# A change to a kernel

A Trainium2 kernel in raw Bass for eight cores. Each change is traced through the code before it is run; then its result is given, and at the end why.

## The inputs

From the reference program:

~~~python
D_MODEL = 1024
BATCH = 1
SEQ = 512
DEPTH = 2
CHUNK = 64
N_MEM = 256
N_MIXERS = 4
EPS = 1e-6
ROPE_THETA = 10000.0
A_EXPAND = 128
A_HEADS = D_MODEL // A_EXPAND
A_KDIM = A_EXPAND
A_VDIM = D_MODEL // A_HEADS
A_WIDTH = A_HEADS * A_KDIM
B_KERNEL = 31
B_WIDTH = D_MODEL
C_HEAD_DIM = 64
C_Q_HEADS = D_MODEL // C_HEAD_DIM
C_GROUP = 8
C_KV_HEADS = C_Q_HEADS // C_GROUP
C_WINDOW = 128
C_WINDOW_CHUNKS = C_WINDOW // CHUNK
C_Q_WIDTH = C_Q_HEADS * C_HEAD_DIM
C_KV_WIDTH = C_KV_HEADS * C_HEAD_DIM
D_HEAD_DIM = 64
D_HEADS = D_MODEL // D_HEAD_DIM
D_WIDTH = D_HEADS * D_HEAD_DIM
D_QBLOCK = 128
X_HEADS = 4
X_HEAD_DIM = 128
X_WIDTH = X_HEADS * X_HEAD_DIM
MIX_WIDTH = D_MODEL
OUT_IN = MIX_WIDTH + X_WIDTH
A_IN = 4 * A_WIDTH + X_WIDTH
B_IN = 2 * B_WIDTH + X_WIDTH
C_IN = C_Q_WIDTH + 2 * C_KV_WIDTH + X_WIDTH
D_IN = 3 * D_WIDTH + D_HEADS + X_WIDTH
FFN_HIDDEN = -(-8 * D_MODEL // (3 * 256)) * 256
kernel_name = "hybrid_interleaved_streaming_trunk"
~~~

The reference program's inputs, by name, type and shape, before any split over the cores:

~~~text
x: float32 [1, 512, 1024]
mem: float32 [1, 256, 1024]
positions: int32 [1, 512]
norm_mix_g: float32 [2, 1024]
norm_ffn_g: float32 [2, 1024]
w_out: float32 [2, 1536, 1024]
xattn_w_kv: float32 [2, 1024, 1024]
ffn_w_gu: float32 [2, 1024, 5632]
ffn_w_down: float32 [2, 2816, 1024]
mem_norm_g: float32 [1024]
final_norm_g: float32 [1024]
a_w_in: float32 [1, 1024, 4608]
a_b_in: float32 [1, 4608]
a_lb_table: float32 [3, 1024]
a_onorm_g: float32 [1, 128]
b_w_in: float32 [1, 1024, 2560]
b_b_in: float32 [1, 2560]
b_dw_w: float32 [1, 31, 1024]
b_dw_b: float32 [1, 1024]
b_ln_g: float32 [1, 1024]
b_ln_b: float32 [1, 1024]
c_w_in: float32 [0, 1024, 1792]
c_b_in: float32 [0, 1792]
c_sinks: float32 [0, 16]
d_w_in: float32 [0, 1024, 3600]
d_b_in: float32 [0, 3600]
~~~

## The kernel

This version passes the check below. Parts that the changes do not touch are left out, as marked.

~~~python
from contextlib import ExitStack
import numpy as np
import concourse.bass as bass
from concourse import mybir
F32 = mybir.dt.float32
F32R = mybir.dt.float32r
U32 = mybir.dt.uint32
ALU = mybir.AluOpType
ACT = mybir.ActivationFunctionType
AX_X = mybir.AxisListType.X
NCORES = 8
P = 128
EPS = 1e-6
S, D, M = 512, 1024, 256
OWN = S // NCORES
KT = D // P
XH = 4
XW = XH * P
MT = M // P
NH = D // P
FH = 2816
NB = FH // 256
TAPS = 31
NLB = 3
TILES = 4
PRIOR = (TILES - 1) * P
LEVELS = 8
XSCALE = float(P) ** -0.5
BLK = 512
CHUNK = 4 * BLK
STAGES = (("i", 4), ("q", 4), ("fz", 4), ("xq0", 2), ("kv0", 4), ("g", 4), ("keys1a", 1), ("out0", 6), ("keys1b", 1),
          ("gu0", 2 * NB), ("down0", NB), ("vals1", 2), ("conv", 6), ("xq1", 2), ("conv3", 2), ("out1", 6), ("gu1", 2 * NB),
          ("down1", NB))
NCH = sum(n for _, n in STAGES)
STORED = {}
for _name, _n in STAGES:
    STORED[_name] = sum(n for _, n in STAGES[:[name for name, _ in STAGES].index(_name)])
USES = [(name, n, STORED[name]) for name, n in STAGES]
USES[[name for name, _ in STAGES].index("vals1")] = ("vals1a", 1, STORED["vals1"])
USES.insert([name for name, _, _ in USES].index("out1"), ("vals1b", 1, STORED["vals1"] + 1))
_names = [name for name, _, _ in USES]
_at, _to = _names.index("conv3"), _names.index("xq1")
USES.insert(_to, USES.pop(_at))
FIRST, STORE = {}, []
# ... lines 45 to 52 stand in the diff
    RAW, (RAW + 1, RAW + 2, RAW + 3), (RAW + 4, RAW + 5), RAW + 6, RAW + 7, RAW + 8, RAW + 10)
VALUE_SLOT = RAW + 9
AT_VALUE = FIRST["xq0"]
AT_STATE = FIRST["g"] + 1
AT_OUT = FIRST["gu0"] + 3
AT_REST = FIRST["gu0"] + 9
ROWS_END = FIRST["conv"] + 2
AT_ROW0 = FIRST["conv"] + 21
AT_BIAS = FIRST["conv"] + 17
AT_MEM = FIRST["conv"] + 23
AT_ROW2 = FIRST["conv"] + 20
AT_ROW1 = FIRST["conv"] + 22
AT_KEY = FIRST["conv"] + 26
ADDED = {AT_VALUE: VALUE_SLOT, AT_STATE: MIX_SLOT, AT_STATE + 1: ROW_SLOTS[0], AT_STATE + 2: ROW_SLOTS[1], AT_OUT: ROW_SLOTS[2],
         AT_REST: REST_SLOT, AT_ROW0: ROW_SLOTS[0], AT_BIAS: BIAS_SLOT, AT_MEM: MEM_SLOTS[0], AT_MEM + 1: MEM_SLOTS[1],
         AT_ROW2: ROW_SLOTS[2], AT_ROW1: ROW_SLOTS[1], AT_KEY: KEY_SLOT}
FETCHES = list(range(NCH))
FETCHES.insert(FIRST["conv"] + 2, FETCHES.pop(FIRST["vals1b"]))
SLOT, _held = [None] * NCH, list(range(RAW))
for _n in FETCHES:
    if _n == FIRST["out1"]:
        _held.append(SLOT[FIRST["vals1b"]])
    if _n in ADDED:
        _slot = ADDED[_n]
    else:
        _slot = _held.pop(0)
        while _slot == MIX_SLOT or _slot == VALUE_SLOT and _n > FIRST["out0"] + 1 or _slot in ROW_SLOTS and ROWS_END <= _n < AT_ROW0:
            _slot = _held.pop(0)
    if _n != FIRST["vals1b"]:
        _held.append(_slot)
    SLOT[_n] = _slot
# ... lines 84 to 89 stand in the diff
COL, NCOL = {}, 0
for _name, _n in (("mix0", KT), ("mix1", KT), ("ffn0", KT), ("ffn1", KT), ("mem", KT), ("fz", NH), ("q", NH), ("xq0", XH),
                  ("xq1", XH), ("lb", NLB * NH), ("a_on", 1), ("lng", KT), ("lnb", KT), ("dwb", KT), ("dw", TAPS * KT),
                  ("valid", TILES)):
    COL[_name] = NCOL
    NCOL += _n
MAIN, MEM0, FFN0, MIX1, FFN1, FINAL = 0, 4, 6, 7, 8, 9
GAIN = ["mix0"] * TILES + ["mem"] * MT + ["ffn0", "mix1", "ffn1"]
OUT_ORDER = [4, 5, 0, 1, 2, 3]
TAP_CUT = 16
SUMS = (0, 2, 1, 3, 5, 4, 6, 7)
SUMMED = {r: i + 1 for i, r in enumerate(SUMS)}
MEAN_STEPS = ((0, 6), (6, 7), (7, 8))
def build():
    nc = bass.Bass("TRN2", target_bir_lowering=False, dynamic_dma_scratch_size=1024)
    dram = lambda name, shape, kind="ExternalInput": nc.dram_tensor(name, shape, F32, kind=kind).ap()
    weights = dram("weights", [NCH, P, CHUNK])
    xw = dram("xw", [TILES, P, D])
    mem = dram("mem", [MT, P, D])
    cst_in = dram("cst", [P, NCOL])
    rows_in = dram("rows", [1, 5 * D])
    out = dram("out", [OWN, D], "ExternalOutput")
    with ExitStack() as ctx:
        where = [nc.sbuf_base + (-nc.sbuf_base) % 64]
        def place(name, shape, dt=F32, at=None):
            size = 4
            for n in shape[1:]:
                size *= n
            if at is None:
                at = where[0]
                where[0] += size + (-size) % 32
            return nc.alloc_sbuf_tensor_at(name, shape, dt, offset=at)
        def sem(name):
            return ctx.enter_context(nc.semaphore(name))
        ident = place("ident", [P, P])
        fold = place("fold", [P, P])
        at_mask = where[0]
        mask = place("mask", [P, LEVELS - 1, P // 2])
        dw_rows = place("dw_rows", [P, KT, TAPS], at=at_mask)
        cst = place("cst_sb", [P, NCOL])
        small = place("small", [P, 160])
        at_xg = where[0]
        xg = place("xg", [P, 2, BLK])
        at_bias = where[0]
        bias_rows = place("bias_rows", [P, 2 * D])
        at_memH = where[0]
        memH = place("memH", [P, KT, M], F32R)
        at_memL = where[0]
        memL = place("memL", [P, KT, M], F32R)
        at_keys = where[0]
        keysT = place("keysT", [P, XH, M])
        vals = place("vals", [P, MT, XW])
        x = place("x", [P, D])
        at_raw = where[0]
        raw = place("raw", [P, RAW, CHUNK])
        wL = place("wL", [P, RAW, CHUNK], F32R, at=at_raw)
        wH = place("wH", [P, HI, CHUNK], F32R)
        at_hn = where[0]
        hnH = place("hnH", [P, TILES, KT, P], F32R)
        hnL = place("hnL", [P, TILES, KT, P], F32R)
        at_v = where[0]
        v = place("v", [P, TILES, D])
        at_f = where[0]
        fm = place("fm", [P, NH, P])
        at_k = where[0]
        kb = place("kb", [P, NH, P])
        at_q = where[0]
        qb = place("qb", [P, NH, P])
        at_sig = where[0]
        mrow = place("mrow", [P, MT, D])
        sig = place("sig", [P, 2, TILES * P], at=at_sig)
        at_mix = where[0]
        nkd = place("nkd", [P, 2, PRIOR], at=at_mix)
        kdT = place("kdT", [P, 2, PRIOR], at=at_mix + 3072)
        run = place("run", [P, 2, PRIOR + 8], at=at_mix + 6144)
# ... lines 165 to 189 left out
        actH = place("actH", [P, 2 * NB, P], F32R, at=at_hn)
        actL = place("actL", [P, 2 * NB, P], F32R, at=at_hn + 11 * KB)
# ... lines 192 to 206 left out
        raw_slots, lo_slots = [raw[:, i, :] for i in range(RAW)], [wL[:, i, :] for i in range(RAW)]
# ... lines 208 to 217 left out
        act1 = place("act1", [P, 2 * NB, P], F32R, at=at_hn)
# ... lines 219 to 228 left out
        n_sq, n_ms, n_root, n_scaled, n_tr, n_gain, n_hi, n_lo = (sem("n_" + n) for n in (
            "sq", "ms", "root", "scaled", "tr", "gain", "hi", "lo"))
# ... lines 231 to 241 left out
        o_acc, o_sq, o_ms, o_root, o_gated, o_tr, o_hi, o_lo = (sem("o_" + n) for n in (
            "acc", "sq", "ms", "root", "gated", "tr", "hi", "lo"))
# ... lines 244 to 246 left out
        c_glu, c_sig, c_u, c_tr, c_ub, c_prod_pool, c_prod_dve, c_prod_act, c_sum, c_done = (sem("c_" + n) for n in (
            "glu", "sig", "u", "tr", "ub", "prod_pool", "prod_dve", "prod_act", "sum", "done"))
        ln_sum, ln_cent, ln_sq, ln_part, ln_scaled, ln_var, ln_ms, ln_root, ln_norm, ln_silu, ln_hi, ln_lo = (sem("ln_" + n) for n in (
            "sum", "cent", "sq", "part", "scaled", "var", "ms", "root", "norm", "silu", "hi", "lo"))
# ... lines 251 to 258 left out
        CONV = [FIRST["conv"], FIRST["conv"] + 2, FIRST["conv"] + 4, FIRST["conv3"]]
# ... lines 260 to 301 left out
        def row_window(r, w):
            u = ub[:, r, OWN - TAPS + 1 + w.start:]
            return bass.AP(tensor=u.tensor, offset=u.offset, ap=[list(u.ap[0]), [1, OWN], [1, w.stop - w.start]])
# ... lines 305 to 307 left out
        def part(n, b):
            w = slice(b * BLK, (b + 1) * BLK)
            return wH[:, PLACE[n] % HI, w], lo_slots[SLOT[n]][:, w]
        def whole(n, b):
            return raw_slots[SLOT[n]][:, b * BLK:(b + 1) * BLK]
        def stat_tile(n, b):
            w = slice(b * P, (b + 1) * P)
            return wH[:, PLACE[n] % HI, w], lo_slots[SLOT[n]][:, w]
# ... lines 316 to 318 left out
        def _(sp):
# ... lines 320 to 353 left out
            for n in FETCHES[2:]:
# ... lines 355 to 363 left out
                if n == FIRST["down1"]:
# ... lines 365 to 371 left out
        def _(pool):
# ... lines 373 to 408 left out
            pool.wait_ge(lo_ready, PLACE[FIRST["i"] + 3] + 1)
# ... lines 410 to 420 left out
        def _(act):
            A = nc.scalar.activation
            def hi(n):
                i = PLACE[n]
                act.wait_ge(landed[SLOT[n]], 16 * HELD[n])
                if i >= HI:
                    act.wait_ge(chunk_done, SPLIT[i - HI] + 1)
                A(wH[:, i % HI, :], raw_slots[SLOT[n]], ACT.Copy).then_inc(hi_ready, 1)
            def ahead(n):
                if n in PLACE and PLACE[n] + AHEAD < len(SPLIT):
                    hi(SPLIT[PLACE[n] + AHEAD])
# ... lines 432 to 477 left out
            hi(0)
            square(1)
            root(1)
            hi(1)
# ... lines 482 to 487 left out
            hi(2)
# ... lines 489 to 520 left out
                    if h >= 2:
                        act.wait_ge(kd_done, h - 1)
                    A(sig[:, h % 2, :], ps[:, h % 2, :], ACT.Sigmoid, bias=c1("fz", h)).then_inc(z_sig, 1)
                    if h == 0:
                        query(1)
                    if h:
                        decay_copy(h - 1)
            for c in range(2):
                ahead(FIRST["xq0"] + c)
                if c == 0:
                    decay_copy(NH - 1)
            act.wait_ge(st_acc, NH)
            A(state[:, :, :], heads(2), ACT.Copy).then_inc(st_done, 1)
            act.wait_ge(chunk_done, FIRST["xq0"] + 2)
            A(xqrow[:, :], ps[:, 0, :], ACT.Copy).then_inc(xq_row, 1)
            for c in range(4):
                ahead(FIRST["kv0"] + c)
                if c == 0:
                    act.wait_ge(xq_tr, 1)
                    for h in range(XH):
                        A(xqT[:, h, :], ps[:, 1, h * P:(h + 1) * P], ACT.Identity, bias=c1("xq0", h)).then_inc(xq_done, 1)
                if c < 2:
                    keys_copy(FIRST["kv0"] + c, c, c)
                if c == 3:
                    values_copy(FIRST["kv0"] + 3)
                if c == 2:
                    softmax_exp(0, P)
            for c in range(4):
                ahead(FIRST["g"] + c)
                if c == 0:
                    act.wait_ge(pt_tr, 1)
                    A(probT[:, :, :, :], ps[:, 2:4, :], ACT.Copy).then_inc(pt_copy, 1)
                if c == 1:
                    act.wait_ge(xo_acc, 1)
                    A(mixH[:, KT:, :], ps[:, 4, :].rearrange("p (h t) -> p h t", t=P), ACT.Copy).then_inc(xo_hi, 1)
                if c == 2:
                    act.wait_ge(g_row, 1)
                    A(gate[:, 0:BLK], gate[:, 0:BLK], ACT.Silu).then_inc(g_done, 1)
                if c == 3:
                    act.wait_ge(o_acc, 1)
                    A(junk[:, :], ps[:, 2:4, :], ACT.Square).then_inc(o_sq, 1)
                    table_for(ACT.Sqrt)
                    act.wait_ge(o_ms, 1)
                    A(sm(ORT, 0, NH), sm(OMS, 0, NH), ACT.Sqrt).then_inc(o_root, 1)
            table_for(ACT.Silu)
            act.wait_ge(g_row, 2)
            A(gate[:, BLK:D], gate[:, BLK:D], ACT.Silu).then_inc(g_done, 1)
            ahead(FIRST["keys1a"])
            keys_copy(FIRST["keys1a"], 0, 5)
            for half in range(2):
                act.wait_ge(o_tr, half + 1)
                A(mixH[:, 4 * half:4 * half + 4, :], ps[:, 6 + half, :].rearrange("p (h t) -> p h t", t=P), ACT.Copy,
                  scale=c1("a_on")).then_inc(o_hi, 1)
            for c in range(5):
                ahead(FIRST["out0"] + c)
            def hidden_hi(j):
                act.wait_ge(act_tr[0], j + 1)
                A(actH[:, 2 * j:2 * j + 2, :], ps[:, 4 + j % 2, 0:256].rearrange("p (k t) -> p k t", t=P),
                  ACT.Copy).then_inc(act_hi[0], 1)
            norm_hi(FFN0)
            ahead(FIRST["keys1b"] - 1)
            ahead(FIRST["keys1b"])
            keys_copy(FIRST["keys1b"], 1, 5)
            square(FFN0)
            ahead(FIRST["gu0"])
            root(FFN0)
            act.wait_ge(n_root, FFN0 + 1)
            for j in range(NB):
                if j:
                    ahead(FIRST["gu0"] + 2 * j)
                ahead(FIRST["gu0"] + 2 * j + 1)
                act.wait_ge(chunk_done, FIRST["gu0"] + 2 * j + 2)
                if j >= 2:
                    act.wait_ge(h_done[0], j - 1)
                A(silu0[:, j % 2, :], ps[:, j % 4, 0:256], ACT.Silu, scale=sm(RT, FFN0)).then_inc(h_silu[0], 1)
# ... lines 596 to 613 stand in the diff
                A(ub[:, 2 * j:2 * j + 2, :], ps[:, 4 + j % 2, 0:256].rearrange("p (k t) -> p k t", t=P), ACT.Copy).then_inc(c_ub, 1)
            def unit_sigmoid(j):
                if j == 0:
                    table_for(ACT.Sigmoid)
                act.wait_ge(c_glu, j + 1)
                A(glu[:, j % 2, 0:256], glu[:, j % 2, 0:256], ACT.Sigmoid).then_inc(c_sig, 1)
            def conv_taps(r, to, first, last):
                act.wait_ge(c_ub, r // 2 + 1)
                for t in range(first, last):
                    ins = A(to[:, :, t], ub[:, r, OWN - TAPS + 1 + t:2 * OWN - TAPS + 1 + t], ACT.Copy, scale=c1("dw", t * KT + r))
                if last == TAPS:
                    ins.then_inc(c_prod_act, 1)
            unit_sigmoid(0)
            unit_copy(0)
            conv_taps(1, rows_act[:, 0, :, :], 0, 15)
            unit_sigmoid(1)
            conv_taps(1, rows_act[:, 0, :, :], 15, 26)
            unit_copy(1)
            conv_taps(1, rows_act[:, 0, :, :], 26, TAPS)
            conv_taps(3, rows_act[:, 1, :, :], 0, 9)
            unit_sigmoid(2)
            conv_taps(3, rows_act[:, 1, :, :], 9, 20)
            unit_copy(2)
            conv_taps(3, rows_act[:, 1, :, :], 20, TAPS)
            act.wait_ge(c_sum, SUMMED[2])
            conv_taps(4, rows_dve, 0, 4)
            unit_sigmoid(3)
            conv_taps(4, rows_dve, 4, 12)
            unit_copy(3)
            conv_taps(4, rows_dve, 12, 26)
            act.wait_ge(chunk_done, FIRST["xq1"] + 2)
            A(halves[:, 0, :], ps[:, 6, :], ACT.Copy, scale=sm(RT, MIX1)).then_inc(xq_row, 1)
            conv_taps(4, rows_dve, 26, TAPS)
            act.wait_ge(xq_tr, 2)
            for h in range(XH):
                A(xqT1[:, h, :], ps[:, 7, h * P + OWN:(h + 1) * P], ACT.Identity, bias=c1("xq1", h)).then_inc(xq_done, 1)
            table_for(ACT.Exp)
            hi(FIRST["out1"] + 2)
            softmax_exp(1, OWN)
            act.wait_ge(s_rcp, 1)
            for h in range(XH):
                ins = A(prob1[0:OWN, h, :], prob1[0:OWN, h, :], ACT.Copy, scale=small[0:OWN, ERCP + h:ERCP + h + 1])
            ins.then_inc(s_norm, 1)
            values_copy(FIRST["vals1b"])
            act.wait_ge(pt_tr, 2)
            A(probT1[:, :, :, :], ps[:, 0, :], ACT.Copy).then_inc(pt_copy, 1)
            act.wait_ge(ln_cent, 1)
            A(ysq[:, :, :], y[:, :, :], ACT.Square).then_inc(ln_sq, 1)
            table_for(ACT.Sqrt)
            act.wait_ge(xo_blank, 1)
            act.wait_ge(xo_acc, 2)
            A(xo1[:, :, 0:OWN], ps[:, 1, 0:XH * OWN].rearrange("p (h t) -> p h t", t=OWN), ACT.Copy).then_inc(xo_hi, 1)
            act.wait_ge(ln_ms, 1)
            A(yrstd[:, :], yrstd[:, :], ACT.Sqrt).then_inc(ln_root, 1)
            table_for(ACT.Silu)
            for half in range(2):
                ks = slice(4 * half, 4 * half + 4)
                act.wait_ge(ln_norm, half + 1)
                A(yn[:, ks, :], y[:, ks, :], ACT.Silu).then_inc(ln_silu, 1)
            for half in range(2):
                ks = slice(4 * half, 4 * half + 4)
                act.wait_ge(ln_silu, half + 1)
                A(mix1[:, ks, 0:OWN], yn[:, ks, :], ACT.Copy).then_inc(ln_hi, 1)
            def evacuate():
                act.wait_ge(chunk_done, FIRST["out1"] + 6)
                A(halves[:, 0, :], ps[:, 6, :], ACT.Copy).then_inc(r_out, 1)
            hi(FIRST["out1"] + 3)
            hi(FIRST["out1"] + 4)
            for c in range(2, 6):
                ahead(FIRST["out1"] + c)
            evacuate()
            table_for(ACT.Sqrt)
            norm_hi(FFN1)
            ahead(FIRST["gu1"])
            square(FFN1)
            ahead(FIRST["gu1"] + 1)
            root(FFN1)
            table_for(ACT.Silu)
            def gate_up(j):
                act.wait_ge(chunk_done, FIRST["gu1"] + 2 * j + 2)
# ... lines 694 to 705 left out
            for j in range(1, NB + 1):
                after = FIRST["gu1"] + 2 * j
# ... lines 708 to 715 left out
            for c in range(2, NB):
                ahead(FIRST["down1"] + c)
# ... lines 718 to 732 left out
        def _(dve):
# ... lines 734 to 739 left out
            def lo(n):
                i = PLACE[n]
                dve.wait_ge(hi_ready, i + 1)
                if n == FIRST["i"]:
                    dve.wait_ge(own_done, 1)
                if n == FIRST["i"] + 1:
                    dve.wait_ge(v_acc, 1)
                V.tensor_tensor(lo_slots[SLOT[n]], raw_slots[SLOT[n]], wH[:, i % HI, :].bitcast(F32), ALU.subtract).then_inc(lo_ready, 1)
            def ahead(n):
                if n in PLACE and PLACE[n] + AHEAD < len(SPLIT):
                    lo(SPLIT[PLACE[n] + AHEAD])
# ... lines 751 to 813 left out
            lo(0)
            norm_gain(1)
            mean(2)
            lo(1)
# ... lines 818 to 825 left out
            lo(2)
# ... lines 827 to 871 left out
            def level(lv):
# ... lines 873 to 876 left out
                else:
# ... lines 878 to 880 left out
                    at = sum(D >> m for m in range(1, lv - 1))
# ... lines 882 to 886 left out
                    if lv < LEVELS - 1:
                        V.tensor_tensor(Be, Be, T[:, :, 1:2].broadcast_to([P, nb, L]), ALU.mult)
                        at = sum(D >> m for m in range(1, lv))
# ... lines 890 to 896 left out
                    later = lambda t: t.rearrange("p h (n two l) -> p h n two l", two=2, l=L)[:, :, :, 1, :]
                    V.copy_predicated(later(att[:, :, :]), mask[:, lv - 1, :].rearrange("p (n l) -> p n l", l=L).bitcast(U32)
                                      .unsqueeze(1).broadcast_to([P, NH, P // (2 * L), L]),
                                      ps[:, 6 + lv % 2, :].rearrange("p (h n l) -> p h n l", h=NH, l=L)).then_inc(lv_taken, 1)
            def gate_row(half):
                dve.wait_ge(chunk_done, FIRST["g"] + 2 * half + 2)
                V.tensor_tensor(gate[:, half * BLK:(half + 1) * BLK], ps[:, half, :],
                                bias_rows[:, D + half * BLK:D + (half + 1) * BLK], ALU.add).then_inc(g_row, 1)
            def attention_out():
                dve.wait_ge(xo_hi, 1)
                V.tensor_tensor(mixL[:, KT:, :], ps[:, 4, :].rearrange("p (h t) -> p h t", t=P), mixH[:, KT:, :].bitcast(F32),
                                ALU.subtract).then_inc(xo_lo, 1)
            for c in range(2):
                ahead(FIRST["xq0"] + c)
                level(c)
            for c in range(4):
                ahead(FIRST["kv0"] + c)
                if c == 2:
                    softmax_max(0, P)
                level(2 + c)
                if c == 2:
                    softmax_norm(0, P)
            ahead(FIRST["g"])
            level(6)
            ahead(FIRST["g"] + 1)
            level(7)
            gate_row(0)
            attention_out()
            ahead(FIRST["g"] + 2)
            ahead(FIRST["g"] + 3)
            dve.wait_ge(o_sq, 1)
            link(V.reduce_sum(sm(OSS, 0, NH), junk[:, :].rearrange("p (h d) -> p h d", d=P), AX_X))
            link(V.tensor_scalar(sm(OMS, 0, NH), sm(OSS, 0, NH), 1.0 / P, EPS, ALU.mult, ALU.add))
            V.reciprocal(sm(OMS, 0, NH), sm(OMS, 0, NH)).then_inc(o_ms, 1)
            dve.wait_ge(o_root, 1)
            link(V.tensor_tensor(gated[:, :, :], heads(2), sm(ORT, 0, NH).unsqueeze(2).broadcast_to([P, NH, P]), ALU.mult))
            gate_row(1)
            dve.wait_ge(g_done, 2)
            V.tensor_tensor(gated[:, :, :], gated[:, :, :], gate[:, :].rearrange("p (h d) -> p h d", d=P),
                            ALU.mult).then_inc(o_gated, 1)
            ahead(FIRST["keys1a"])
            for half in range(2):
                dve.wait_ge(o_hi, half + 1)
                ks = slice(4 * half, 4 * half + 4)
                V.scalar_tensor_tensor(out=mixL[:, ks, :], in0=ps[:, 6 + half, :].rearrange("p (h t) -> p h t", t=P),
                                       scalar=c1("a_on"), in1=mixH[:, ks, :].bitcast(F32),
                                       op0=ALU.mult, op1=ALU.subtract).then_inc(o_lo, 1)
            for c in range(5):
                ahead(FIRST["out0"] + c)
            def renew(bank, folded=False):
                for half in range(2):
                    if folded:
                        dve.wait_ge(r_fold, half + 1)
                    w = slice(half * BLK, (half + 1) * BLK)
                    V.tensor_tensor(x[:, w], ps[:, bank + half, :], x[:, w], ALU.add).then_inc(x_new, 1)
            dve.wait_ge(chunk_done, FIRST["keys1b"])
            renew(0)
            norm_gain(FFN0)
            norm_lo(FFN0)
            ahead(FIRST["keys1b"] - 1)
            ahead(FIRST["keys1b"])
            mean(FFN0)
            def hidden_lo(j):
                dve.wait_ge(act_hi[0], j + 1)
                ks = slice(2 * j, 2 * j + 2)
                V.tensor_tensor(actL[:, ks, :], ps[:, 4 + j % 2, 0:256].rearrange("p (k t) -> p k t", t=P),
                                actH[:, ks, :].bitcast(F32), ALU.subtract).then_inc(act_lo[0], 1)
            for j in range(NB):
                ahead(FIRST["gu0"] + 2 * j)
                ahead(FIRST["gu0"] + 2 * j + 1)
                dve.wait_ge(h_silu[0], j + 1)
                if j >= 2:
                    dve.wait_ge(act_tr[0], j - 1)
                V.scalar_tensor_tensor(out=hid0[:, j % 2, :], in0=ps[:, j % 4, 256:512], scalar=sm(RT, FFN0), in1=silu0[:, j % 2, :],
                                       op0=ALU.mult, op1=ALU.mult).then_inc(h_done[0], 1)
# ... lines 972 to 990 stand in the diff
            def unit_rows(j):
                dve.wait_ge(chunk_done, CONV[j] + 2)
                if j >= 2:
                    dve.wait_ge(c_u, j - 1)
                V.scalar_tensor_tensor(out=glu[:, j % 2, :], in0=ps[:, j % 2, :], scalar=sm(RT, MIX1),
                                       in1=bias_rows[:, j * BLK:(j + 1) * BLK], op0=ALU.mult, op1=ALU.add).then_inc(c_glu, 1)
            def unit(j):
                dve.wait_ge(c_sig, j + 1)
                if j >= 2:
                    dve.wait_ge(c_tr, j - 1)
                V.scalar_tensor_tensor(out=urow[:, j % 2, :], in0=glu[:, j % 2, 256:], scalar=c1("valid"), in1=glu[:, j % 2, 0:256],
                                       op0=ALU.mult, op1=ALU.mult).then_inc(c_u, 1)
            def conv_products(r, to, w=slice(0, TAPS)):
                dve.wait_ge(c_ub, r // 2 + 1)
                dve.wait_ge(dw_turned, 1)
                V.tensor_tensor(to[:, :, w], row_window(r, w), row_weights(r, w), ALU.mult).then_inc(c_prod_dve, 1)
            def tap_sum(r, src, produced):
                dve.wait_ge(*produced)
                V.reduce_sum(y[:, r, :], src, AX_X).then_inc(c_sum, 1)
            dwb = cst[:, COL["dwb"]:COL["dwb"] + KT].unsqueeze(2).broadcast_to([P, KT, OWN])
            def add_bias(first, last):
                dve.wait_ge(c_sum, max(SUMMED[r] for r in range(first, last)))
                V.tensor_tensor(y[:, first:last, :], y[:, first:last, :], dwb[:, first:last, :], ALU.add).then_inc(c_done, 1)
            unit_rows(0)
            unit(0)
            conv_products(0, rows_dve)
            unit_rows(1)
            unit(1)
            tap_sum(0, rows_dve[:, :, :], (c_prod_dve, 1))
            dve.wait_ge(c_sum, SUMMED[0])
            conv_products(2, rows_dve)
            unit_rows(2)
            unit(2)
            tap_sum(2, rows_dve[:, :, :], (c_prod_dve, 2))
            tap_sum(1, rows_act[:, 0, :, :], (c_prod_act, 1))
            unit_rows(3)
            unit(3)
            tap_sum(3, rows_act[:, 1, :, :], (c_prod_act, 2))
            dve.wait_ge(c_sum, SUMMED[1])
            conv_products(6, rows_act[:, 0, :, :])
            tap_sum(5, rows_pool[:, :, :], (c_prod_pool, 1))
            tap_sum(4, rows_dve[:, :, :], (c_prod_act, 3))
            add_bias(0, 6)
            softmax_max(1, OWN)
            tap_sum(6, rows_act[:, 0, :, :], (c_prod_dve, 3))
            add_bias(6, 7)
            dve.wait_ge(s_exp, 2 * XH)
            V.reciprocal(small[0:OWN, ERCP:ERCP + XH], small[0:OWN, ESUM:ESUM + XH]).then_inc(s_rcp, 1)
            tap_sum(7, rows_act[:, 1, :, :], (c_prod_pool, 2))
            add_bias(7, 8)
            columns_of = lambda name: cst[:, COL[name]:COL[name] + KT].unsqueeze(2).broadcast_to([P, KT, OWN])
            wide = lambda t: t.unsqueeze(1).broadcast_to([P, KT, OWN])
            dve.wait_ge(ln_sum, 1)
            V.tensor_tensor(y[:, :, :], y[:, :, :], wide(ps[:, 4, 0:OWN]), ALU.subtract).then_inc(ln_cent, 1)
            dve.wait_ge(ln_sq, 1)
            V.reduce_sum(ypart[:, :], ysq[:, :, :].rearrange("p k t -> p t k"), AX_X).then_inc(ln_part, 1)
            V.tensor_tensor(y[:, :, :], y[:, :, :], columns_of("lng"), ALU.mult).then_inc(ln_scaled, 1)
            dve.wait_ge(ln_var, 1)
            link(V.tensor_scalar(yrstd[:, :], ps[:, 4, OWN:P], EPS, None, ALU.add))
            V.reciprocal(yrstd[:, :], yrstd[:, :]).then_inc(ln_ms, 1)
            dve.wait_ge(ln_scaled, 1)
            dve.wait_ge(ln_root, 1)
            for half in range(2):
                ks = slice(4 * half, 4 * half + 4)
                link(V.tensor_tensor(y[:, ks, :], y[:, ks, :], wide(yrstd[:, :])[:, ks, :], ALU.mult))
                V.tensor_tensor(y[:, ks, :], y[:, ks, :], columns_of("lnb")[:, ks, :], ALU.add).then_inc(ln_norm, 1)
            lo(FIRST["out1"] + 2)
            for half in range(2):
                ks = slice(4 * half, 4 * half + 4)
                dve.wait_ge(ln_hi, half + 1)
                V.tensor_tensor(mix1[:, ks, OWN:P], yn[:, ks, :], mix1[:, ks, 0:OWN].bitcast(F32), ALU.subtract).then_inc(ln_lo, 1)
            def evacuate():
                dve.wait_ge(chunk_done, FIRST["out1"] + 6)
                V.tensor_copy(halves[:, 1, :], ps[:, 7, :]).then_inc(r_out_dve, 1)
            lo(FIRST["out1"] + 3)
            lo(FIRST["out1"] + 4)
            for c in range(2, 4):
                ahead(FIRST["out1"] + c)
# ... lines 1069 to 1072 left out
            ahead(FIRST["gu1"] - 2)
            ahead(FIRST["gu1"] - 1)
# ... lines 1075 to 1090 left out
            ahead(FIRST["gu1"])
            ahead(FIRST["gu1"] + 1)
            for j in range(1, NB + 1):
                after = FIRST["gu1"] + 2 * j
# ... lines 1095 to 1100 left out
            hidden_lo1(NB - 1)
            for c in range(2, NB):
                ahead(FIRST["down1"] + c)
# ... lines 1104 to 1118 left out
        def _(pe):
            mm = nc.tensor.matmul
            def ready(n, b=0):
                if b == 0:
                    pe.wait_ge(lo_ready, PLACE[n] + 1)
# ... lines 1124 to 1175 left out
            def prior_rows(t):
                wide = lambda k: part(FIRST["i"] + k // 4, k % 4)
                for k in range(KT):
                    if k % 4 == 0:
                        pe.wait_ge(n_hi, 2 * t + k // 4 + 1)
                        pe.wait_ge(hi_ready, PLACE[FIRST["i"] + k // 4] + 1)
                    mm(ps[:, t, :], hnH[:, t, k, :], wide(k)[0], start=(k == 0), stop=False)
                for k in range(KT):
                    if k % 4 == 0:
                        pe.wait_ge(lo_ready, PLACE[FIRST["i"] + k // 4] + 1)
# ... lines 1186 to 1347 left out
            for h in range(NH):
                to = heads(2)[:, h, :]
                mm(to, att[:, h, :], v[:, v_at(0), h * P:(h + 1) * P], start=True, stop=False)
                ins = mm(to, qb[:, h, :], state[:, h, :], start=False, stop=True)
            ins.then_inc(o_acc, 1)
            main_rows(FIRST["g"] + 3, 3, 1, main)
            def gated_turn():
                pe.wait_ge(o_gated, 1)
                for half in range(2):
                    for h in range(4):
                        ins = nc.tensor.transpose(ps[:, 6 + half, h * P:(h + 1) * P], gated[:, 4 * half + h, :], ident[:, :])
                    ins.then_inc(o_tr, 1)
            def pairs(n, pair, bank, product, a, first, last):
                for kk in range(2):
                    for b in range(2):
                        ready(n, 2 * kk + b)
                        ins = product(ps[:, bank + b, :], a(2 * pair + kk), part(n, 2 * kk + b), first and kk == 0, last and kk == 1)
                ins.then_inc(chunk_done, 1)
            keys(FIRST["keys1a"], 5)
            gated_turn()
            pe.wait_ge(xo_lo, 1)
            pe.wait_ge(g_row, 2)
            for c, pair in enumerate(OUT_ORDER):
                if c == 2:
                    pe.wait_ge(o_lo, 2)
                pairs(FIRST["out0"] + c, pair, 0, exact, lambda k: (mixH[:, k, :], mixL[:, k, :]), c == 0, c == 5)
            def hidden_turn(j):
                pe.wait_ge(h_done[0], j + 1)
                if j == 1:
                    pe.wait_ge(kv_k, 4)
                if j >= 2:
                    pe.wait_ge(act_lo[0], j - 1)
                for k in range(2):
                    ins = nc.tensor.transpose(ps[:, 4 + j % 2, k * P:(k + 1) * P], hid0[:, j % 2, k * P:(k + 1) * P], ident[:, :])
                ins.then_inc(act_tr[0], 1)
            pe.wait_ge(kv_k, 3)
            head_keys(FIRST["keys1b"], 0, 5)
            turn(FFN0)
            head_keys(FIRST["keys1b"], 1, 5).then_inc(chunk_done, 1)
            pe.wait_ge(n_lo, 2 * FFN0 + 2)
            for j in range(NB):
                if j >= 4:
                    pe.wait_ge(h_done[0], j - 3)
                for c in range(2):
                    main_rows(FIRST["gu0"] + 2 * j + c, c, j % 4, (lambda k: hfH[:, k, :], lambda k: hfL[:, k, :]))
                if j:
                    hidden_turn(j - 1)
            for c in range(NB):
                pe.wait_ge(act_lo[0], c + 1)
                pairs(FIRST["down0"] + c, c, 6, exact, lambda k: (actH[:, k, :], actL[:, k, :]), c == 0, c == NB - 1)
                if c == 2:
                    hidden_turn(NB - 1)
            def unit_turn(j):
                pe.wait_ge(c_u, j + 1)
                if j >= 2:
                    pe.wait_ge(c_ub, j - 1)
                for k in range(2):
                    ins = nc.tensor.transpose(ps[:, 4 + j % 2, k * P:(k + 1) * P], urow[:, j % 2, k * P:(k + 1) * P], ident[:, :])
                ins.then_inc(c_tr, 1)
            pe.wait_ge(consts, 3)
            values(FIRST["vals1a"], 0, 0, 2)
            turn(MIX1)
            values(FIRST["vals1a"], 0, 2, 4)
            pe.wait_ge(n_gain, 2 * MIX1 + 2)
            def whole_rows(n, c, bank, first=0, last=4):
                pe.wait_ge(landed[SLOT[n]], 16 * HELD[n])
                for kk in range(first, last):
                    k = 4 * c + kk
                    ins = mm(ps[:, bank, :], hn1[:, k, :], whole(n, kk), start=(k == 0), stop=(k == KT - 1))
                if last == 4:
                    ins.then_inc(chunk_done, 1)
            def split_rows(n, c, bank):
                pe.wait_ge(unit_lo, c + 1)
                for kk in range(4):
                    ready(n, kk)
# ... lines 1423 to 1435 stand in the diff
            whole_rows(CONV[3], 0, 1)
            unit_turn(2)
            whole_rows(CONV[3] + 1, 1, 1)
            whole_rows(FIRST["xq1"], 0, 6)
            unit_turn(3)
            whole_rows(FIRST["xq1"] + 1, 1, 6)
            values(FIRST["vals1b"], 1, 0, 1)
            pe.wait_ge(xq_row, 2)
            for h in range(XH):
                ins = nc.tensor.transpose(ps[:, 7, h * P:(h + 1) * P], halves[:, 0, h * P:(h + 1) * P], ident[:, :])
            ins.then_inc(xq_tr, 1)
            values(FIRST["vals1b"], 1, 1, 2)
            scores(1, xqT1, OWN)
            values(FIRST["vals1b"], 1, 2, 4)
            def half_width(n, c, bank, a):
                for kk in range(4):
                    ready(n, kk)
                    k = 4 * (c % 2) + kk
                    ins = both(ps[:, bank, :], a(k), part(n, kk), k == 0, k == KT - 1)
                ins.then_inc(chunk_done, 1)
            def half_unsplit(n, c, bank, a):
                pe.wait_ge(landed[SLOT[n]], 16 * HELD[n])
                for kk in range(4):
                    ins = mm(ps[:, bank, :], a(4 * c + kk), whole(n, kk), start=False, stop=(kk == 3))
                ins.then_inc(chunk_done, 1)
            def pair_unsplit(n, pair, bank, a):
                pe.wait_ge(landed[SLOT[n]], 16 * HELD[n])
                for kk in range(2):
                    for b in range(2):
                        ins = mm(ps[:, bank + b, :], a(2 * pair + kk), whole(n, 2 * kk + b), start=False, stop=False)
                ins.then_inc(chunk_done, 1)
            def fold_turn(bank, rows):
                for k in range(4):
                    ins = mm(ps[:, bank, k * OWN:(k + 1) * OWN], rows[:, k * P:(k + 1) * P], fold[:, OWN:P], start=True, stop=True)
                return ins
            own_turned = lambda k: ps[:, 2 + 3 * (k // 4), (k % 4) * OWN:(k % 4 + 1) * OWN]
            def own_turn(half):
                for k in range(4 * half, 4 * half + 4):
                    mm(own_turned(k), x[:, k * P:(k + 1) * P], ident[:, OWN:P], start=(k % 4 == 0), stop=False)
            def channel_mean(bank, t, first, last):
                for r in range(first, last):
                    ins = mm(ps[:, bank, 0:OWN], sm(INV_D).broadcast_to([P, P]), t[:, r, :], start=(r == 0), stop=(r == KT - 1))
                return ins
            def fold_rows():
                for b in range(2):
                    pe.wait_ge((r_out, r_out_dve)[b], 1)
                    mm(ps[:, 6 + b, :], fold[:, :], halves[:, b, :], start=True, stop=True).then_inc(r_fold, 1)
            def mixed(c):
                pairs(FIRST["out1"] + c, OUT_ORDER[c], 6, both, lambda k: mix1[:, k, :], False, c == 5)
            def attended(c):
                n = FIRST["out1"] + c
                pe.wait_ge(landed[SLOT[n]], 16 * HELD[n])
                for kk in range(2):
                    for b in range(2):
                        ins = mm(ps[:, 6 + b, :], xo1[:, 2 * c + kk, :], whole(n, 2 * kk + b), start=(c == 0 and kk == 0), stop=False)
                ins.then_inc(chunk_done, 1)
            pe.wait_ge(c_ub, 4)
            own_turn(1)
            for i, (first, last) in enumerate(MEAN_STEPS):
                pe.wait_ge(c_done, i + 1)
                ins = channel_mean(4, y, first, last)
                if i == 0:
                    for j in range(KEEP_UP):
                        mm(ps[:, 1, 0:256], ident[:, :], x[:, 0:256], start=True, stop=True)
                    pe.wait_ge(s_norm, 2)
                    for t in range(MT):
                        for h in range(XH):
                            at = (t * XH + h) * OWN
                            turned_prob = nc.tensor.transpose(ps[:, 0, at:at + OWN], prob1[0:OWN, h, t * P:(t + 1) * P], ident[0:OWN, 0:OWN])
                    turned_prob.then_inc(pt_tr, 1)
            ins.then_inc(ln_sum, 1)
            pe.wait_ge(kv_v, 2)
            own_turn(0)
            pe.wait_ge(pt_copy, 2)
            for h in range(XH):
# ... lines 1511 to 1537 left out
            for j in range(NB):
                if j >= 4:
                    pe.wait_ge(r_gu, j - 3)
                for c in range(2):
                    n = FIRST["gu1"] + 2 * j + c
                    if n in PLACE:
# ... lines 1544 to 1553 left out
            def spread_gain():
                pe.wait_ge(in_fin, 16)
                pe.wait_ge(h_done[1], NB - 1)
# ... lines 1557 to 1561 left out
            for c in range(NB - 1):
                pe.wait_ge(act_lo[1], c + 1)
                if FIRST["down1"] + c in PLACE:
                    pairs(FIRST["down1"] + c, c, 6, both, lambda k: act1[:, k, :], c == 0, False)
                else:
                    pair_unsplit(FIRST["down1"] + c, c, 6, lambda k: act1[:, k, :].bitcast(F32))
                if c == 0:
                    hidden_fold(NB - 1)
                if c == 2:
                    spread_gain()
            pe.wait_ge(act_lo[1], NB)
            for b in range(2):
                for kk in range(2):
                    ready(NCH - 1, 2 * kk + b)
                    ins = both(ps[:, 6 + b, :], act1[:, 2 * (NB - 1) + kk, :], part(NCH - 1, 2 * kk + b), False, kk == 1)
# ... lines 1577 to 1595 left out
def kernel(**inputs):
# ... lines 1597 to 1601 left out
    chunks = {
        "q": by_rows(aw[:, 0:D]), "fz": by_heads(aw[:, D:2 * D]), "i": by_rows(aw[:, 2 * D:3 * D]),
        "g": by_rows(aw[:, 3 * D:4 * D]), "xq0": by_rows(aw[:, 4 * D:]),
        "conv": by_rows(beside(bw[:, D:2 * D], bw[:, 0:D])), "xq1": by_rows(bw[:, 2 * D:]),
# ... lines 1606 to 1611 left out
    kv1, conv = chunks["kv1"], chunks["conv"]
    chunks.update(keys1a=kv1[0:1], keys1b=kv1[1:2], vals1=kv1[2:4], conv=conv[0:6], conv3=conv[6:8])
    weights = np.ascontiguousarray(np.concatenate([chunks[name] for name, _ in STAGES]))
    vectors = {
        "mix0": a["norm_mix_g"][0], "mix1": a["norm_mix_g"][1], "ffn0": a["norm_ffn_g"][0], "ffn1": a["norm_ffn_g"][1],
        "mem": a["mem_norm_g"], "fz": ab[D:2 * D], "q": ab[0:D], "xq0": ab[4 * D:], "xq1": bb[2 * D:], "lb": a["a_lb_table"],
# ... lines 1618 to 1634 left out
    r = run_bass_kernel_spmd(nc, per_core, core_ids=list(range(NCORES)))
    return np.concatenate([r.results[core]["out"] for core in range(NCORES)])[None]
~~~

## The check

Each version is built for the chip and then run in the instruction-level simulator with its race detector on. The run must end, and the outputs must be finite and agree with the reference within bounds. A version can fail by a data race, a semaphore race, a deadlock, NaN or inf, wrong values, a read of memory that it has not written, or a refusal by the build. The simulator fills memory that was never written with NaN and refuses most reads of bytes that still belong to an earlier tile.

## Change 1, to the kernel above

~~~diff
--- before.py
+++ after.py
@@ -45,8 +45,8 @@
 for _name, _n, _at in USES:
     FIRST[_name] = len(STORE)
     STORE += range(_at, _at + _n)
-RAW, HI = 8, 4
-WHOLE = [FIRST["conv"]] + list(range(FIRST["conv"] + 3, FIRST["xq1"] + 2)) + [FIRST["out1"], FIRST["out1"] + 1, FIRST["gu1"] + 1, FIRST["down1"] + 3]
+RAW, HI = 6, 6
+WHOLE = list(range(FIRST["conv"] + 5, FIRST["xq1"] + 2)) + [FIRST["out1"], FIRST["out1"] + 1, FIRST["gu1"] + 1, FIRST["down1"] + 3]
 SPLIT = [n for n in range(NCH) if n not in WHOLE]
 PLACE = {n: i for i, n in enumerate(SPLIT)}
 MIX_SLOT, ROW_SLOTS, MEM_SLOTS, REST_SLOT, BIAS_SLOT, KEY_SLOT, NSLOT = (
@@ -84,6 +84,8 @@
 BEFORE = [max([m for m in range(n) if SLOT[m] == SLOT[n]], default=None) for n in range(NCH)]
 HELD = [sum(SLOT[m] == SLOT[n] for m in range(n + 1)) for n in range(NCH)]
 AHEAD = 3
+DOWN_SPLITS = [[SPLIT[PLACE[FIRST["down0"]] + AHEAD + i] for i in range(c + max(0, c - 4) // 2, c + 1 + max(0, c - 3) // 2)]
+               for c in range(NB - 2)]
 WARM_UP = 11
 KEEP_WARM = 7
 KEEP_UP = 2
@@ -596,18 +598,19 @@
                 if j:
                     hidden_hi(j - 1)
             for c in range(NB - 2):
-                ahead(FIRST["down0"] + c)
+                for n in DOWN_SPLITS[c]:
+                    hi(n)
                 if c == 2:
                     hidden_hi(NB - 1)
             table_for(ACT.Sqrt)
-            hi(FIRST["conv"] + 1)
+            hi(FIRST["conv"] + 3)
             square(MIX1)
             for half in range(2):
                 ks = slice(4 * half, 4 * half + 4)
                 act.wait_ge(n_gain, 2 * MIX1 + half + 1)
                 A(hn1H[:, ks, :], hn1[:, ks, :], ACT.Copy).then_inc(unit_hi, 1)
             root(MIX1)
-            hi(FIRST["conv"] + 2)
+            hi(FIRST["conv"] + 4)
             hi(FIRST["vals1b"])
             def unit_copy(j):
                 act.wait_ge(c_tr, j + 1)
@@ -972,19 +975,20 @@
                 if j:
                     hidden_lo(j - 1)
             for c in range(NB - 2):
-                ahead(FIRST["down0"] + c)
+                for n in DOWN_SPLITS[c]:
+                    lo(n)
                 if c == 2:
                     hidden_lo(NB - 1)
             dve.wait_ge(chunk_done, FIRST["vals1a"])
             renew(6)
-            lo(FIRST["conv"] + 1)
+            lo(FIRST["conv"] + 3)
             norm_gain(MIX1)
             mean(MIX1)
             for half in range(2):
                 ks = slice(4 * half, 4 * half + 4)
                 dve.wait_ge(unit_hi, half + 1)
                 V.tensor_tensor(hn1L[:, ks, :], hn1[:, ks, :], hn1H[:, ks, :].bitcast(F32), ALU.subtract).then_inc(unit_lo, 1)
-            lo(FIRST["conv"] + 2)
+            lo(FIRST["conv"] + 4)
             lo(FIRST["vals1b"])
             dve.wait_ge(in_rows1, 16)
             dve.wait_ge(n_root, MIX1 + 1)
@@ -1423,13 +1427,13 @@
                     k = 4 * c + kk
                     ins = exact(ps[:, bank, :], (hn1H[:, k, :], hn1L[:, k, :]), part(n, kk), k == 0, k == KT - 1)
                 ins.then_inc(chunk_done, 1)
-            whole_rows(CONV[0], 0, 0)
+            split_rows(CONV[0], 0, 0)
             split_rows(CONV[0] + 1, 1, 0)
             split_rows(CONV[1], 0, 1)
             unit_turn(0)
-            whole_rows(CONV[1] + 1, 1, 1)
+            split_rows(CONV[1] + 1, 1, 1)
             pe.wait_ge(c_glu, 1)
-            whole_rows(CONV[2], 0, 0)
+            split_rows(CONV[2], 0, 0)
             unit_turn(1)
             whole_rows(CONV[2] + 1, 1, 0)
             pe.wait_ge(c_glu, 2)
~~~

### Trace

1. The diff, hunk by hunk.
 - `RAW, HI = 6, 6` replaces 8, 4. It changes the raw/`wL` ring, the `wH` ring, `SLOT`, and the named slots at RAW+0..RAW+9. `WHOLE` loses conv, conv+3 and conv+4, so `SPLIT` and `PLACE` change.
 - `DOWN_SPLITS` is a new table of chunks per down0 step.
 - ACT: the down0 loop calls `hi` over the table. The later calls become conv+3 and conv+4 in place of conv+1 and conv+2. `hi_ready` and `wH` are touched.
 - DVE: the same change for `lo`, touching `lo_ready` and the `wL` slots.
 - PE: conv chunks 0, 3 and 4 go from `whole_rows` to `split_rows`, in banks 0, 1 and 0.

2. Numbering from `USES`: i 0-3, q 4-7, fz 8-11, xq0 12-13, kv0 14-17, g 18-21, keys1a 22, out0 23-28, keys1b 29, gu0 30-51, down0 52-62, vals1a 63, conv 64-69. The pop and insert put conv3 before xq1: conv3 70-71, xq1 72-73. Then vals1b 74, out1 75-80, gu1 81-102, down1 103-113. NCH = 114.

3. Old `WHOLE` is 64, 67-73, 75, 76, 82, 106. New `WHOLE` is 69-73, 75, 76, 82, 106. The new `SPLIT` is therefore 0..68, 74, 77..81, 83..105, 107 and on. New places: PLACE[n] = n up to 68, PLACE[74] = 69, PLACE[77] = 70.

4. Space. `raw` takes RAW × 8192 bytes per partition and `wH` takes HI × 8192. Before, 12 × 8192 = 98304; after, the same. `at_hn` and everything behind it stay at their addresses. The boundary between `raw` and `wH` moves down 16384 bytes. Whether a hidden overlay sits on that range is in left-out lines, and nothing is concluded from it.

5. Does the `wH` ring hold? `hi` waits `chunk_done` for `SPLIT[i - HI] + 1`. For chunk 55 that is SPLIT[49] = 49, so chunk_done >= 50. For chunk 65 it is SPLIT[59], so chunk_done >= 60. Both `part` and `hi` index with `% HI`, so the six buffers agree, and the reuse wait is attached to the writer.

6. Is the raw ring too short for the lead? The conversion runs at most a few chunks ahead of PE, and `_held` starts with six entries. Each ordinary fetch takes the oldest slot. The fetch loop's waits are left out. `landed` and `HELD` are derived from the new `SLOT`, so their counts follow. Nothing printed breaks here.

7. `DOWN_SPLITS` by hand. The base is PLACE[52] + AHEAD = 55, and i runs over range(c + max(0,c-4)//2, c + 1 + max(0,c-3)//2).
 - c=0: range(0,1), chunk 55. c=1, 2, 3: chunks 56, 57, 58.
 - c=4: range(4, 5+0), chunk 59.
 - c=5: range(5+0, 6+1), chunks 60, 61.
 - c=6: range(6+1, 7+1), chunk 62.
 - c=7: range(7+1, 8+2), chunks 63, 64.
 - c=8: range(8+2, 9+2), chunk 65.
 
 Eleven entries result: 55..65, contiguous and without a repeat.

8. Does the gu0 part end where the table begins? The last gu0 call is `ahead(FIRST["gu0"] + 2 * j + 1)` with j = 10, that is `ahead(51)`, which gives SPLIT[54] = 54. The join to 55 is exact. The lead also joins before that: out0 steps 23..27 give 26..30, keys1b-1 gives 31, keys1b gives 32, and gu0 30 gives 33.

9. What follows the loop? `hi(FIRST["conv"] + 3)` is hi(67), then `hi(FIRST["conv"] + 4)` is hi(68), then hi(74). Chunk 66 = conv+2, which is in the new `SPLIT` at place 66, is in neither list. The printed context shows no other call between the c loop and `table_for(ACT.Sqrt)`, and none between hi(68) and hi(74). Could the same counting show a gap in the passing code? There the loop gives `ahead(52..60)` = 55..63, then hi(65) at place 64, hi(66) at place 65 and hi(74) at place 66. That is complete, so the counting is sound and the gap is new.

10. The effect on the counter. Each `hi` adds one to `hi_ready`. After chunks 0..65 it stands at 66. hi(67) first waits `chunk_done` for SPLIT[61]+1 = 62, which down0 reaches, and then makes it 67.

11. DVE comes to `lo(FIRST["conv"] + 3)` = lo(67): `dve.wait_ge(hi_ready, i + 1)` with i = PLACE[67] = 67, so hi_ready >= 68. The value is 67. Another ACT `hi` is needed before DVE can move. Its earlier `dve.wait_ge(chunk_done, FIRST["vals1a"])` needs 63, reached by down0's last chunk, whose own split is long done, so DVE does arrive at lo(67).

12. Can ACT supply the 68th? After hi(67) it runs `square(MIX1)`, then `act.wait_ge(n_gain, 2 * MIX1 + half + 1)` before any further `hi`. hi(68) stands behind that wait and behind `root(MIX1)`. The increments of `n_gain` for MIX1 come from `norm_gain(MIX1)` on DVE, which is placed after lo(67). Its body is left out, but its call is after the blocked wait. DVE waits for ACT and ACT waits for DVE. ACT and DVE queues are strict FIFO by the Trainium skill's PSUM page, so neither call can overtake.

13. Could PE or Pool break it? PE waits `pe.wait_ge(n_gain, 2 * MIX1 + 2)` before conv, so it halts too. `hi_ready` is incremented only in ACT's `hi` in the printed lines. Pool's part is left out, but its printed relation to the splits is a wait on `lo_ready`.

14. The remaining PE places, briefly. `split_rows(CONV[0], 0, 0)` waits unit_lo >= 1 and reads hn1H/hn1L rows k = 0..3. c=1 waits 2. `start` is at k == 0 and `stop` at k == 7, so each two-chunk group still opens and closes. conv+4 opens bank 0 with `start`, still behind `pe.wait_ge(c_glu, 1)`. conv+5 stays whole and adds to it. Those lines are coherent, but `split_rows` of conv+2 would need `ready(66)`, for which no split exists: even without the cycle, its high half would be stale.

15. Weighing. The missing chunk 66 leaves `hi_ready` one short, and the first wait that meets this is lo(67) on DVE, with ACT held on `n_gain`. This happens on every schedule. An unseen overlay over the moved raw/`wH` boundary could race earlier, but no printed line shows one. The stale-operand fault lies behind the cycle. The forecast is a deadlock around the second norm, after down0.

Verdict before the run: it deadlocks (chance of passing: 3 in 100).

### Result

The version deadlocked.

~~~text
DeadlockException: Deadlock detected!
simulate(): machine quiescent with 5 timeline(s) still parked — deadlock:
  Core 0: DVE waits for ACT, ACT waits for DVE.
  Core 0: DVE is stuck at I-1747 (EventSemaphore, just before kernel.py:750): hi_ready (Sem116) is 67 and must be >= 68. ACT I-874 (Activation, kernel.py:430) would add 1, but comes 8 instructions after I-866, where ACT is stuck; 36 more instructions would add to it.
  Core 0: ACT is stuck at I-866 (EventSemaphore, just before kernel.py:611): n_gain (Sem137) is 14 and must be >= 15. DVE I-1750 (TensorTensor, kernel.py:771) would add 1, but comes 3 instructions after I-1747, where DVE is stuck; 3 more instructions would add to it.
  Core 0: SP is stuck at I-289 (EventSemaphore, just before kernel.py:346): chunk_done (Sem118) is 64 and must be >= 65. PE I-3783 (Matmult, kernel.py:1131) would add 1, but comes 14 instructions after I-3769, where PE is stuck; 48 more instructions would add to it.
  Core 0: PL is stuck at I-440 (EventSemaphore, just before kernel.py:406): c_ub (Sem202) is 0 and must be >= 3. ACT I-882 (Activation, kernel.py:617) would add 1, but comes 16 instructions after I-866, where ACT is stuck; 3 more instructions would add to it.
  Core 0: PE is stuck at I-3769 (EventSemaphore, just before kernel.py:1129): n_gain (Sem137) is 14 and must be >= 16. DVE I-1750 (TensorTensor, kernel.py:771) would add 1, but comes 3 instructions after I-1747, where DVE is stuck; 3 more instructions would add to it.
~~~

## Trying a fix

Step 9 found it: chunk 66 is in neither list, so DVE at I-1747 sees hi_ready 67, must be 68, and ACT at I-866 sees n_gain 14, must be 15. DOWN_SPLITS must supply twelve entries, 55..66; both engines read it, so one change mends both.

~~~diff
--- before.py
+++ after.py
@@ -85,5 +85,5 @@
 HELD = [sum(SLOT[m] == SLOT[n] for m in range(n + 1)) for n in range(NCH)]
 AHEAD = 3
-DOWN_SPLITS = [[SPLIT[PLACE[FIRST["down0"]] + AHEAD + i] for i in range(c + max(0, c - 4) // 2, c + 1 + max(0, c - 3) // 2)]
+DOWN_SPLITS = [[SPLIT[PLACE[FIRST["down0"]] + AHEAD + i] for i in range(c + max(0, c - 3) // 2, c + 1 + max(0, c - 2) // 2)]
                for c in range(NB - 2)]
 WARM_UP = 11
~~~

Steps c = 4, 6 and 8 now take two chunks each, the last 65 and 66, so hi(67) lifts hi_ready to 68 and lo(67) passes. hi(66) needs chunk_done 61 and slot 5 freed by chunk 57, both within down0. The main risk is that chunks 67 and 68 read hn1H and hn1L after unit_turn(0), later than before; a left-out overlay there could race. That risk is moderate. Chance of passing: 82 in 100.

The patched version passed the check.

The run confirms the table of twelve entries and shows no race from chunks 67 and 68 reading `hn1H` and `hn1L` later; the forecast's risk of an overlay there rested on left-out lines. The patched version was not run on a chip. The patch cures the fault for both engines, adds no wait beyond those that chunk 66's own `hi` and `lo` bring, and keeps every part of the change.

## Why change 1 failed

The deciding rule is in the code: `lo` waits for `hi_ready` to reach `PLACE[n] + 1`, and `ready` on PE waits for `lo_ready` in the same way, so every chunk of `SPLIT` needs one conversion on each engine, in order. Before the change the loop's `ahead` calls gave chunks 55 to 63 and the calls by name gave 65, 66 and 74, which are places 55 to 66 without a gap. ScalarE and VectorE queues are strict FIFO by the Trainium skill's PSUM page, so a chip would hang too (not run).

The trace in hindsight. Step 9 decided it, and steps 10 to 12 followed it to the wait that blocks; these steps hold. Step 12 took the increments of `norm_gain` from a left-out body, and the message confirms them. Steps 4 and 6 left the moved raw/`wH` boundary and the fetch waits open. The patched version keeps `RAW, HI = 6, 6` and passes, which settles both for the simulator. The second fault of step 14, conv+2 multiplied without its split, is absent from the patched version, where c = 8 converts 65 and 66.

To carry over. When a change moves chunks into a list whose waits count by place, enumerate every conversion call, loop table and named calls together, and check that each place appears once and in order; one omission leaves the counter one short for the next wait.
